# A change to a kernel

A Trainium2 kernel in Tile for eight cores. Each change is traced through the code before it is run; then its result is given, and at the end why.

## The inputs

From the reference program:

~~~python
D_MODEL = 1024
BATCH = 1
SEQ = 1024
DEPTH = 2
FOX_HEADS = 8
FOX_HEAD_DIM = 64
FOX_WIDTH = FOX_HEADS * FOX_HEAD_DIM
RET_HEADS = 4
RET_HEAD_DIM = 128
RET_WIDTH = RET_HEADS * RET_HEAD_DIM
MIX_WIDTH = FOX_WIDTH + RET_WIDTH
IN_COLS = 3 * FOX_WIDTH + FOX_HEADS + 4 * RET_WIDTH
D_FF = 4 * D_MODEL
Q_BLOCK = 128
RET_CHUNK = 128
ROPE_BASE = 10000.0
LN_EPS = 1e-5
GN_EPS = 1e-5
DEEPNORM_ALPHA = (2 * DEPTH) ** 0.25
DEEPNORM_BETA = (8 * DEPTH) ** -0.25
kernel_name = "fox_retention_hybrid_deepnorm"
SPLITS = [FOX_WIDTH, 2 * FOX_WIDTH, 3 * FOX_WIDTH, 3 * FOX_WIDTH + FOX_HEADS,
          3 * FOX_WIDTH + FOX_HEADS + RET_WIDTH, 3 * FOX_WIDTH + FOX_HEADS + 2 * RET_WIDTH,
          3 * FOX_WIDTH + FOX_HEADS + 3 * RET_WIDTH]
_drawn_inputs = setup_float32
def setup_float32(seed: int = 0) -> dict:
    key = jax.random.key(0)
    ks = jax.random.split(key, 12)
    f32 = jnp.float32
    x = jax.random.normal(ks[0], (BATCH, SEQ, D_MODEL), f32)
    w_in = jax.random.normal(ks[1], (DEPTH, D_MODEL, IN_COLS), f32) * D_MODEL ** -0.5
    col = jnp.arange(IN_COLS)
    is_value = (((col >= SPLITS[1]) & (col < SPLITS[2]))
                | ((col >= SPLITS[5]) & (col < SPLITS[6])))
    w_in = w_in * jnp.where(is_value, DEEPNORM_BETA, 1.0).astype(f32)
    w_out = jax.random.normal(ks[2], (DEPTH, MIX_WIDTH, D_MODEL), f32) * (MIX_WIDTH ** -0.5 * DEEPNORM_BETA)
    w_ff1 = jax.random.normal(ks[3], (DEPTH, D_MODEL, D_FF), f32) * (D_MODEL ** -0.5 * DEEPNORM_BETA)
    w_ff2 = jax.random.normal(ks[4], (DEPTH, D_FF, D_MODEL), f32) * (D_FF ** -0.5 * DEEPNORM_BETA)
    ln1_g = 1.0 + 0.02 * jax.random.normal(ks[5], (DEPTH, D_MODEL), f32)
    ln1_b = 0.02 * jax.random.normal(ks[6], (DEPTH, D_MODEL), f32)
    ln2_g = 1.0 + 0.02 * jax.random.normal(ks[7], (DEPTH, D_MODEL), f32)
    ln2_b = 0.02 * jax.random.normal(ks[8], (DEPTH, D_MODEL), f32)
    b_forget = jax.random.uniform(ks[9], (DEPTH, FOX_HEADS), f32, 1.0, 5.0)
    ret_gn_g = 1.0 + 0.02 * jax.random.normal(ks[10], (DEPTH, RET_HEADS, RET_HEAD_DIM), f32)
    return {"x": x, "w_in": w_in, "w_out": w_out, "w_ff1": w_ff1, "w_ff2": w_ff2,
            "ln1_g": ln1_g, "ln1_b": ln1_b, "ln2_g": ln2_g, "ln2_b": ln2_b,
            "b_forget": b_forget, "ret_gn_g": ret_gn_g}
def setup_float32(seed=0):
    import zlib
    import numpy as np
    out = dict(_drawn_inputs(seed))
    spreads = {}
    factors = {'ret_gn_g': 8.0}
    for name, (base, spread) in spreads.items():
        noise = np.random.default_rng([zlib.crc32(name.encode()), seed]).standard_normal(out[name].shape)
        drawn = base * np.exp(spread * noise) if base else spread * noise
        out[name] = __import__('jax').numpy.asarray(drawn.astype(out[name].dtype))
    for name, factor in factors.items():
        out[name] = (out[name] * factor).astype(out[name].dtype)
    return out
def setup_inputs():
    return {k: jnp.asarray(v).astype(jnp.bfloat16) for k, v in setup_float32(0).items()}
~~~

## The kernel

This version passes the check below. Parts that the changes do not touch are left out, as marked.

~~~python
import ml_dtypes
import numpy as np
import concourse.bass as bass
from concourse import mybir
from concourse.libnrt import PhysicalAddress
from concourse.replica_groups import get_dma_mask_from_physical, logical_to_physical_core_id
BF = mybir.dt.bfloat16
F32 = mybir.dt.float32
ALU = mybir.AluOpType
ACT = mybir.ActivationFunctionType
AX = mybir.AxisListType
G = [list(range(8))]
ALPHA = 4.0 ** 0.25
EPS = 1e-5
CORD = (0, 2, 1, 3)
KORD = (0, 1, 4, 5, 2, 3, 6, 7)
CORES = ("core_a", "core_b", "hbm")
def input_shard_spec():
    return {"x": (None, CORES, None)}
def _tables():
    inv = 10000.0 ** (-np.arange(64, dtype=np.float64) / 64)
    t = np.arange(1024, dtype=np.float64)
    ang = t[:, None] * inv[None, :]
    rope = np.concatenate([np.cos(ang), np.cos(ang), -np.sin(ang), np.sin(ang)], 1)
    lg = np.log(1.0 - 2.0 ** (-5.0 - np.arange(4)))[None, :]
    dec = np.concatenate([np.exp(lg * t[:, None]), np.exp(-lg * t[:, None]) * 128.0 ** -0.5], 1)
    return rope.reshape(8, 128, 256).astype(ml_dtypes.bfloat16), dec.reshape(8, 128, 8).astype(np.float32)
def kernel(tc, ins, outs):
# ... lines 29 to 44 left out
    with ExitStack() as es:
        cst = es.enter_context(tc.tile_pool(name="cst", bufs=1))
        wp = es.enter_context(tc.tile_pool(name="wp", bufs=1))
        ffp = es.enter_context(tc.tile_pool(name="ffp", bufs=9))
        act = es.enter_context(tc.tile_pool(name="act", bufs=1))
        wk = es.enter_context(tc.tile_pool(name="wk", bufs=2))
        sm = es.enter_context(tc.tile_pool(name="sm", bufs=4))
        ps = es.enter_context(tc.tile_pool(name="ps", bufs=4, space=bass.MemoryType.PSUM))
        big = es.enter_context(tc.tile_pool(name="big", bufs=2, space=bass.MemoryType.PSUM))
        es.enter_context(tc.manual_schedule(engines={mybir.EngineType.PE, mybir.EngineType.SP, mybir.EngineType.Activation, mybir.EngineType.DVE}))
        x_nat = act.tile([128, 1024], BF, name="Sm")
        nc.sync.dma_start(out=x_nat[:], in_=ins["x"][0])
        pid = nc.sync.partition_id()
        def mm(o, a, b, start, stop):
            nc.tensor.matmul(o, a, b, start=start, stop=stop, skip_group_check=True)
        DEP = mybir.DependencyInfo(mybir.DependencyClass.Sync, mybir.DependencyReason.DATA)
        def after(inst, prior):
            tc.add_manual_dep(inst.ins, prior.ins.name, DEP, reason="stream order")
        stream = []
        def wdma(out, in_, first=None):
            i = nc.sync.dma_start(out=out, in_=in_)
            if first is not None:
                after(i, first)
            if len(stream) >= 9:
                after(i, stream[-4])
            stream.append(i)
            return i
        identt = cst.tile([128, 128], BF, name="identt")
        ident = identt[:]
        nc.scalar.dma_start(out=ident, in_=sq_d[0])
        nc.scalar.preload_act_table_set("natural_log_exp_and_others")
        wz = cst.tile([128, 512], BF, name="wz")
        nc.vector.memset(wz[:], 0.0)
        def load_vf(l):
            w = ins["w_in"]
            wvf = wp.tile([128, 8, 129], BF, name="wvf")
            def cols(start, n):
                return w[l, :, bass.ds(start, n)].rearrange("(k p) n -> p k n", p=128)
            wdma(wvf[:, :, 0:64], cols(pid * 64 + 1024, 64))
            wdma(wvf[:, :, 65:129], cols(pid * 64 + 2568, 64))
            wdma(wvf[:, :, 64:65], cols(pid + 1536, 1))
            return wvf
        def load_qk(l, first=None):
            w = ins["w_in"]
            wqk = wp.tile([128, 8, 128], BF, name="wqk")
            for i in range(2):
                wdma(wqk[:, :, i * 64:i * 64 + 64],
                     w[l, :, bass.ds(pid * 64 + 512 * i, 64)].rearrange("(k p) n -> p k n", p=128), first)
            return wqk
        def load_rqk(l, first=None):
            w = ins["w_in"]
            wrqk = [wp.tile([128, 1024], BF, name=f"wrqk{k}") for k in range(8)]
            for k in range(8):
                wdma(wrqk[k][:], w[l, k * 128:(k + 1) * 128, 1544:2568], first if k == 0 else None)
            return wrqk
        def load_rg(l):
            wrg = wp.tile([128, 8, 512], BF, name="wrg")
            for c in range(4):
                wdma(wrg[:, c * 2:c * 2 + 2, :], ins["w_in"][l, c * 256:(c + 1) * 256, 3080:3592].rearrange("(k p) n -> p k n", p=128))
            return wrg
        def load_out(l):
            gn = wp.tile([128, 512], BF, name="gn")
            wdma(gn[:], ins["ret_gn_g"][l].rearrange("h d -> (h d)").unsqueeze(0).to_broadcast([128, 512]))
            wo = [wp.tile([128, 1024], BF, name=f"wo{k}") for k in range(8)]
            for k in range(8):
                wdma(wo[k][:], ins["w_out"][l, k * 128:(k + 1) * 128, :])
            return wo, gn
        def load_w1(l, c, first=None):
            t = ffp.tile([128, 8, 512], BF, name="wff")
            for h in range(4):
                wdma(t[:, 2 * h:2 * h + 2, :], ins["w_ff1"][l, h * 256:(h + 1) * 256, c * 512:(c + 1) * 512].rearrange("(k p) n -> p k n", p=128),
                     first if h == 0 else None)
            return t
        def load_w2(l, c):
            t = ffp.tile([128, 4, 1024], BF, name="wff")
            for h in range(4):
                r = c * 512 + h * 128
                wdma(t[:, h, :], ins["w_ff2"][l, r:r + 128, :])
            return t
        qa = cst.tile([128, 1024], BF, name="qa")
        ka = cst.tile([128, 1024], BF, name="ka")
        epst = cst.tile([128, 1], F32, name="epst")
# ... lines 127 to 131 left out
        tab = cst.tile([128, 256], BF, name="tab")
        dec = cst.tile([128, 8], F32, name="dec")
        rtab = cst.tile([128, 2, 8, 128], BF, name="rtab")
        lfp = [cst.tile([128, 16], F32, name=f"lfp{i}") for i in range(4)]
# ... lines 136 to 139 left out
        bfg = cst.tile([128, 2], BF, name="bfg")
# ... lines 141 to 143 left out
        def warm(n):
            t = big.tile([128, 1024], F32, name="big")
            for _ in range(n):
                mm(t[:, 0:512], wz[:, 0:128], wz[:], True, True)
        warm(5)
        xT = [wk.tile([128, 2, 128], BF, name=f"xT{c}") for c in range(4)]
        for c in range(4):
            tp = ps.tile([128, 2, 128], BF, name="ps")
# ... lines 152 to 155 left out
        cs = cst.tile([128, 3, 128], BF, name="cs")
        maskneg, mask01, identa = (cs[:, i, :] for i in range(3))
        tri = cst.tile([128, 2, 128], F32, name="tri")
        lnrow = cst.tile([64, 128], BF, name="lnrow")
# ... lines 160 to 169 left out
        wrg = load_rg(0)
        wo, gn = load_out(0)
        w1s = ffp.tile([128, 8, 512], BF, name="wff")
        w2s = ffp.tile([128, 4, 1024], BF, name="wff")
        for h in range(4):
            wdma(w1s[:, 2 * h:2 * h + 2, :], ins["w_ff1"][0, h * 256:(h + 1) * 256, bass.ds(pid * 512, 512)].rearrange("(k p) n -> p k n", p=128))
        for h in range(4):
            wdma(w2s[:, h, :], ins["w_ff2"][0, bass.ds(pid * 512 + h * 128, 128), :])
        w1, w2 = [], []
        lnp = cst.tile([128, 64], F32, name="lnp")
        def ln_stats(yh):
            st = sm.tile([128, 2, 6], F32, name="lnst")
            for hf in range(2):
                nc.vector.bn_stats(st[:, hf, :], yh[hf])
            mv = sm.tile([128, 2], F32, name="lnmv")
            nc.vector.bn_aggr(mv[:], st[:].rearrange("p a b -> p (a b)"))
            rstd = sm.tile([128, 1], F32, name="lnr")
            nc.scalar.activation(rstd[:], mv[:, 1:2], ACT.Ln, bias=epst[:])
            nc.scalar.activation(rstd[:], rstd[:], ACT.Exp, scale=-0.5)
            nmr = sm.tile([128, 1], F32, name="lnn")
            nc.vector.scalar_tensor_tensor(nmr[:], mv[:, 0:1], -1.0, rstd[:], ALU.mult, ALU.mult)
            return mv, rstd, nmr
        def ln_T(yh, gi, bi):
            mv, rstd, nmr = ln_stats(yh)
            xh = [wk.tile([128, 256], BF, name=f"xh{c}") for c in range(4)]
            warm(6)
            for c in range(4):
                src = yh[c // 2][:, c % 2 * 256:c % 2 * 256 + 256]
                if c < 2:
                    nc.vector.tensor_scalar(xh[c][:], src, mv[:, 0:1], rstd[:], ALU.subtract, ALU.mult)
                else:
                    nc.scalar.activation(xh[c][:], src, ACT.Identity, bias=nmr[:], scale=rstd[:])
            xo = [wk.tile([128, 2, 128], BF, name=f"xT{c}") for c in range(4)]
            for c in CORD:
                tp = ps.tile([128, 2, 128], BF, name="ps")
                for j in range(2):
                    nc.tensor.transpose(tp[:, j, :], xh[c][:, j * 128:(j + 1) * 128], ident)
                for j in range(2):
                    k = c * 2 + j
                    if c >= 2:
                        nc.scalar.activation(xo[c][:, j, :], tp[:, j, :], ACT.Identity,
                                             bias=lnp[:, bi + k:bi + k + 1], scale=lnp[:, gi + k:gi + k + 1])
                    else:
                        nc.vector.tensor_scalar(xo[c][:, j, :], tp[:, j, :], lnp[:, gi + k:gi + k + 1],
                                                lnp[:, bi + k:bi + k + 1], ALU.mult, ALU.add)
            return xo
        def residual(yh, xt):
            for k in range(8):
                mm(yh[k // 4][:, k % 4 * 128:(k % 4 + 1) * 128], xt[k // 2][:, k % 2, :], identa, k % 4 == 0, False)
        for l in range(2):
            xg = [act.tile([128, 8, 2, 128], BF, name=f"xg{c}") for c in range(4)]
            rcv = act.tile([128, 8, 384], BF, name="rcv")
            rrecv = act.tile([128, 8, 64], BF, name="rrecv")
            frecv = act.tile([128, 8, 64], BF, name="frecv")
            ccs = ExitStack()
            cc = ccs.enter_context(tc.collective(
                replica_groups=G, shared_outs=[t[:] for t in (*xg, rcv, rrecv, frecv)], sems=7))
            def a2a(n, dst, src):
                inc = cc.remote_dma_broadcast_einops(dst[:], src[:], remote_sem=cc.sems[n], rearrange="R p S f -> S p R f")
                cc.wait_inc(cc.sems[n], inc, acquire=[dst[:]])
            for c in CORD:
# ... lines 231 to 236 left out
            rs = [act.tile([128, 512], BF, name=f"rs{h}") for h in range(2)]
            rot = act.tile([128, 4, 128], BF, name="rot0")
            snd = act.tile([128, 8, 384], BF, name="snd")
            s4 = snd[:].rearrange("p (h two) c -> p h two c", two=2)
            if l == 0:
                for i in range(2):
                    nc.vector.tensor_tensor(rtab[:, i, :, :], tab[:, i * 128:(i + 1) * 128].unsqueeze(1).to_broadcast([128, 8, 128]),
                                            dec[:].unsqueeze(2).to_broadcast([128, 8, 128]), ALU.mult)
            rp = []
            def rqk(ks):
                if not rp:
                    rp.extend(ps.tile([128, 512], F32, name="ps") for _ in range(2))
                for k in ks:
                    for h in range(2):
                        mm(rp[h][:], xT[k // 2][:, k % 2, :], wrqk[k][:, h * 512:(h + 1) * 512], k == 0, k == 7)
            def rope():
                v3 = lambda t: t.rearrange("p (g d) -> p g d", d=128)
                for h in range(2):
                    nc.scalar.copy(rs[h][:], rp[h][:])
                    t1 = act.tile([128, 512], BF, name=f"rt{2 * h}")
                    t2 = act.tile([128, 512], BF, name=f"rt{2 * h + 1}")
                    cos, sin = (rtab[:, i, 4 * h:4 * h + 4, :] for i in range(2))
                    sv, tv = v3(rs[h][:]), v3(t2[:])
                    nc.vector.tensor_tensor(tv[:, :, 0:64], sv[:, :, 64:128], sin[:, :, 0:64], ALU.mult)
                    nc.vector.tensor_tensor(tv[:, :, 64:128], sv[:, :, 0:64], sin[:, :, 64:128], ALU.mult)
                    nc.vector.tensor_tensor(v3(t1[:]), sv, cos, ALU.mult)
                    nc.vector.tensor_tensor(rot[:] if h == 0 else s4[:, :, 0, 256:384], v3(t1[:]), tv, ALU.add)
            def rope_T(h):
                rt = ps.tile([128, 4, 128], BF, name="ps")
                for g in range(4):
                    nc.tensor.transpose(rt[:, g, :], rot[:, g, :] if h == 0 else s4[:, g, 0, 256:384], ident)
                for d in range(2):
                    (nc.scalar.copy if h == 0 else nc.vector.tensor_copy)(s4[:, :, d, h * 128:(h + 1) * 128], rt[:])
                if h == 1:
                    nc.vector.tensor_copy(s4[:, :, 1, 256:384], s4[:, :, 0, 256:384])
                    a2a(4, rcv, snd)
            rgt = []
            box = {}
            def rg_part(ks):
                if not rgt:
                    rgt.append(ps.tile([128, 512], F32, name="ps"))
                rg = rgt[0]
                for k in ks:
                    mm(rg[:], xT[k // 2][:, k % 2, :], wrg[:, k, :], k == 0, k == 7)
                if ks[-1] == 7:
                    rgr = act.tile([128, 512], BF, name="rs0")
                    nc.scalar.copy(rgr[:], rg[:])
                    rgt.append(rgr)
            def gating():
                rgs = act.tile([128, 512], BF, name="rs1")
                nc.vector.tensor_scalar(rgs[:], rgt[1][:], -80.0, None, ALU.max)
                ge = act.tile([128, 512], F32, name="ge")
                sg = act.tile([128, 512], BF, name="sg")
                nc.scalar.activation(ge[:], rgs[:], ACT.Exp, scale=-1.0)
                nc.scalar.activation(ge[:], ge[:], ACT.Ln, bias=1.0)
                nc.scalar.activation(sg[:], ge[:], ACT.Exp, scale=-1.0)
                rgg = act.tile([128, 512], BF, name="rt0")
                nc.vector.tensor_tensor(rgg[:], rgs[:], gn[:], ALU.mult)
                gate = wk.tile([128, 512], BF, name="gate")
                box["gate"] = lambda: nc.vector.tensor_tensor(gate[:], sg[:], rgg[:], ALU.mult)
                rgt.append(gate)
            if l == 1:
                rqk(range(8))
                rope()
            vfA = big.tile([128, 2, 512], F32, name="big")
            vfB = big.tile([128, 2, 512], F32, name="big")
            qkh = [ps.tile([128, 512], F32, name="ps") for _ in range(2)]
            def qk_k(k):
                for hf in range(2):
                    mm(qkh[hf][:], wqk[:, k, :], xg[k // 2][:, hf * 4:hf * 4 + 4, k % 2, :], k == 0, k == 7)
            for k in KORD:
                for t in range(8):
                    vt, b = ((vfA, t // 3) if t < 6 else (vfB, 0))
                    mm(vt[:, b, t % 3 * 129:(t % 3 + 1) * 129], xg[k // 2][:, t, k % 2, :], wvf[:, k, :],
                       k == 0 and t % 3 == 0, k == 7)
                if l == 0 and k in (1, 3, 5):
# ... lines 313 to 319 left out
            z = sm.tile([128, 8], F32, name="z")
# ... lines 321 to 324 left out
            za = sm.tile([128, 8], F32, name="za")
# ... lines 326 to 328 left out
            V = act.tile([128, 8, 129], BF, name="V")
            nc.scalar.copy(V[:, 0:6, :].rearrange("p (b j) c -> p b j c", j=3), va)
            nc.vector.tensor_copy(V[:, 6:8, :], vb)
            nc.vector.memset(V[:, 6:8, 64:65], 1.0)
            lf = lfp[0][:, 8:16]
            nc.vector.scalar_tensor_tensor(lf, z[:], 0.0, za[:], ALU.min, ALU.subtract)
            for n, (a, b) in enumerate(((1, 2), (0, 2), (0, 4))):
                nc.vector.tensor_tensor(lfp[n + 1][:, 8:16], lfp[n][:, 8 - a:16 - a], lfp[n][:, 8 - b:16 - b], ALU.add)
            nc.vector.memset(V[:, 0:6, 64:65], 1.0)
            if l == 0:
                rqk(range(6))
            cpt = big.tile([128, 1024], F32, name="big")
            cps = cpt[:, 0:8]
            mm(cps, tri[:, 0, :], lf, True, False)
            if l == 0:
                rqk(range(6, 7))
            mm(cps, tri[:, 1, :], lfp[3][:, 8:16], False, True)
            nc.vector.tensor_copy(ka[0:64, 512:1024], qkh[1][64:128, :])
            nc.scalar.activation(qa[0:64, 512:1024], qkh[1][0:64, :], ACT.Copy, scale=0.125)
            nc.scalar.copy(ka[0:64, 0:512], qkh[0][64:128, :])
            cn = sm.tile([128, 8], F32, name="cn")
            csp = sm.tile([128, 8, 3], BF, name="csp")
            nc.vector.tensor_scalar(csp[:, :, 0], cps, -1.0, None, ALU.mult)
            nc.vector.scalar_tensor_tensor(cn[:], cps, -1.0, csp[:, :, 0], ALU.mult, ALU.subtract)
            nc.vector.tensor_copy(csp[:, :, 1], cn[:])
            nc.vector.tensor_tensor(csp[:, :, 2], cn[:], csp[:, :, 1], ALU.subtract)
            nc.scalar.activation(qa[0:64, 0:512], qkh[0][0:64, :], ACT.Copy, scale=0.125)
            if l == 0:
                rqk(range(7, 8))
            else:
                rg_part(range(6))
            cr = big.tile([128, 1024], F32, name="big")
            for j in range(8):
                mm(cr[0:3, j * 128:(j + 1) * 128], csp[:, j, :], ident, True, True)
            nc.vector.tensor_copy(ka[64:67, 0:512], cr[0:3, 0:512])
            nc.scalar.copy(ka[64:67, 512:1024], cr[0:3, 512:1024])
            if l == 0:
                rope()
            Sm = act.tile([128, 8, 128], BF, name="Sm")
            ips = []
            def ret_inner():
                for hf in range(2):
                    ip = ps.tile([128, 4, 128], F32, name="ps")
                    for j in range(4):
                        n = hf * 4 + j
                        mm(ip[:, j, :], rcv[:, n, 128:256], rcv[:, n, 0:128], True, True)
                    ips.append(ip)
            def ret_mask():
                for hf in range(2):
                    nc.vector.tensor_tensor(Sm[:, hf * 4:hf * 4 + 4, :], ips[hf][:], mask01.unsqueeze(1).to_broadcast([128, 4, 128]), ALU.mult)
            def ret_states():
                stp = ps.tile([128, 7, 64], F32, name="ps")
                for n in range(7):
                    for m in range(n + 1):
                        mm(stp[:, n, :], rcv[:, m, 256:384], V[:, m, 65:129], m == 0, m == n)
                st = act.tile([128, 7, 64], BF, name="st")
                nc.scalar.copy(st[:], stp[:])
                return st
            def ret_out(st):
                ro = ps.tile([128, 8, 64], F32, name="ps")
                for n in range(8):
                    mm(ro[:, n, :], Sm[:, n, :], V[:, n, 65:129], True, n == 0)
                    if n:
                        mm(ro[:, n, :], rcv[:, n, 0:128], st[:, n - 1, :], False, True)
                rsend = act.tile([128, 8, 64], BF, name="rsend")
                nc.vector.tensor_copy(rsend[:], ro[:])
                a2a(5, rrecv, rsend)
            def ret_center():
                gst = sm.tile([128, 4, 6], F32, name="gst")
                gmv = sm.tile([128, 4, 2], F32, name="gmv")
                rv = rrecv[:].rearrange("p (h a) b -> p h (a b)", a=2)
                for h in range(4):
                    nc.vector.bn_stats(gst[:, h, :], rv[:, h, :])
                for h in range(4):
                    nc.vector.bn_aggr(gmv[:, h, :], gst[:, h, :])
                rn = wk.tile([128, 4, 128], BF, name="rn")
                nc.vector.tensor_tensor(rn[:], rv, gmv[:, :, 0:1].to_broadcast([128, 4, 128]), ALU.subtract)
                grs = sm.tile([128, 4], F32, name="grs")
                nc.scalar.activation(grs[:], gmv[:, :, 1], ACT.Ln, bias=epst[:])
                nc.scalar.activation(grs[:], grs[:], ACT.Exp, scale=-0.5)
                return rn, grs
            def ret_scale(rn, grs):
                gv = rgt[2][:].rearrange("p (h d) -> p h d", d=128)
                nc.vector.tensor_tensor(gv, gv, grs[:].unsqueeze(2).to_broadcast([128, 4, 128]), ALU.mult)
                nc.vector.tensor_tensor(rn[:], rn[:], gv, ALU.mult)
                return rn[:].rearrange("p h d -> p (h d)")
            fsend = act.tile([128, 8, 64], BF, name="fsend")
            Ss, PTs = {}, {}
            def f_scores(i, S, o, last=True):
                n = (i + 1) * 128
                for b0 in range(0, n, 512):
                    b1 = min(n, b0 + 512)
                    mm(S[:, o + b0:o + b1], qa[0:96, i * 128:(i + 1) * 128], ka[0:96, b0:b1], True, b1 < n)
                mm(S[:, o + n - 128:o + n], ident, maskneg, False, True)
            def f_max(i, S, o):
                nm = sm.tile([128, 1], BF, name=f"nm{i % 4}")
                nc.vector.tensor_reduce(nm[:], S[:, o:o + (i + 1) * 128], AX.X, ALU.max, negate=True)
                Ss[i] = (S, nm)
            def f_big(i):
                S = big.tile([128, 1024], F32, name="big")
                f_scores(i, S, 0)
                f_max(i, S, 0)
            def f_row(i):
                S, nm = Ss[i]
                mm(S[0:1, 0:128], nm[:], ident, True, True)
                (nc.scalar.copy if i == 7 else nc.vector.tensor_copy)(qa[96:97, i * 128:(i + 1) * 128], S[0:1, 0:128])
            def f_probs(pairs):
                T = ps.tile([128, 4, 128], F32, name="ps")
                PT = wk.tile([128, 4, 128], BF, name=f"PT{len(PTs) % 8 // 4}{len(PTs) % 2}")
                for n, (i, j) in enumerate(pairs):
                    mm(T[:, n, :], ka[:, j * 128:(j + 1) * 128], qa[:, i * 128:(i + 1) * 128], n == 0, j < i)
                    if j == i:
                        mm(T[:, n, :], maskneg, ident, False, True)
                    PTs[i, j] = PT[:, n, :]
                return nc.scalar.activation(PT[:, 0:len(pairs), :], T[:, 0:len(pairs), :], ACT.Exp)
            def f_pv(f, i):
                for j in range(i + 1):
                    mm(f[:, i % 4, :], PTs[i, j], V[:, j, 0:65], j == 0, j == i)
            def f_norm(f, h):
                rinv = sm.tile([128, 4], F32, name="rinv")
                nc.vector.reciprocal(rinv[:], f[:, :, 64])
                nc.vector.tensor_tensor(fsend[:, h:h + 4, :], f[:, :, 0:64], rinv[:].unsqueeze(2).to_broadcast([128, 4, 64]), ALU.mult)
            f_big(7)
            if l == 0:
                f_big(6)
                rg_part(range(4))
                rope_T(0)
                f_row(7)
                rope_T(1)
            else:
                ret_inner()
                ret_mask()
                f_big(6)
                rg_part(range(6, 8))
                f_row(7)
            for i in (7, 6, 5, 4):
                f_probs([(i, j) for j in range(4)])
                lastp = f_probs([(i, j) for j in range(4, i + 1)])
                if i == 6:
                    foh = ps.tile([128, 4, 65], F32, name="ps")
# ... lines 469 to 472 left out
                if i > 5:
                    f_big(i - 2)
                elif i == 5:
                    SA = big.tile([128, 1024], F32, name="big")
                    for b, o in ((3, 0), (2, 512), (0, 896)):
                        f_scores(b, SA, o)
                    for b, o in ((3, 0), (2, 512), (0, 896)):
                        f_max(b, SA, o)
                else:
                    gating()
                    SB = big.tile([128, 1024], F32, name="big")
                    f_scores(1, SB, 0)
                    f_max(1, SB, 0)
                if l == 0:
                    if i == 6:
                        rg_part(range(4, 8))
                    if i == 4:
                        ret_inner()
                elif i == 7:
                    box["st"] = ret_states()
                elif i == 6:
                    ret_out(box["st"])
            for b in (3, 2, 0, 1):
                mm(SB[0:1, 512 + b * 128:640 + b * 128], Ss[b][1][:], ident, True, True)
            nc.vector.tensor_copy(qa[96:97, 256:512], SB[0:1, 768:1024])
            nc.scalar.copy(qa[96:97, 0:256], SB[0:1, 512:768])
            f_pv(foh, 4)
            if l == 0:
                box["st"] = ret_states()
            f_norm(foh, 4)
            if l == 0:
                ret_mask()
# ... lines 505 to 507 left out
            if l == 0:
                ret_out(box["st"])
            box["gate"]()
            if l == 1:
                rnc = ret_center()
            fol = ps.tile([128, 4, 65], F32, name="ps")
# ... lines 514 to 518 left out
            if l == 0:
                tpl = ps.tile([128, 64], BF, name="ps")
                nc.tensor.transpose(tpl[:], lnrow[:], ident[0:64, 0:64])
                nc.vector.tensor_copy(lnp[:], tpl[:])
                xg = [act.tile([128, 8, 2, 128], BF, name=f"xg{c}") for c in range(4)]
                frt = [ffp.tile([128, 2, 8, 256], BF, name="wff") for _ in range(2)]
# ... lines 525 to 528 left out
            else:
                fg = [act.tile([128, 8, 256], BF, name=f"xg{c}") for c in range(4)]
                for t in fg:
                    nc.gpsimd.memset(t[:], 0.0)
                c2 = ExitStack()
                cc2 = c2.enter_context(tc.collective(replica_groups=G, shared_outs=[t[:] for t in fg], sems=4))
            yh = [ps.tile([128, 512], F32, name="ps")[:] for _ in range(2)]
            residual(yh, xT)
            warm(6)
            def out_part(part, src, last):
                mts = []
                for g in range(2):
                    tp = ps.tile([128, 2, 128], BF, name="ps")
                    for j in range(2):
                        nc.tensor.transpose(tp[:, j, :], src[:, (g * 2 + j) * 128:(g * 2 + j + 1) * 128], ident)
                    mt = act.tile([128, 2, 128], BF, name=f"mT{part}{g}")
                    (nc.scalar.copy if g or not last else nc.vector.tensor_copy)(mt[:], tp[:])
                    mts.append(mt)
                for hf in range(2):
                    for j in range(4):
                        mm(yh[hf], mts[j // 2][:, j % 2, :], wo[part * 4 + j][:, hf * 512:(hf + 1) * 512],
                           False, last and j == 3)
            fsrc = frecv[:].rearrange("p a b -> p (a b)")
            rn = ret_scale(*(ret_center() if l == 0 else rnc))
            if l == 0:
                out_part(0, fsrc, False)
                out_part(1, rn, True)
            else:
                out_part(1, rn, False)
                out_part(0, fsrc, True)
            x1T = ln_T(yh, l * 8, 16 + l * 8)
            if l == 0:
# ... lines 561 to 569 left out
                hA = [[ps.tile([128, 512], F32, name="ps") for _ in range(2)] for _ in range(2)]
                hB = [big.tile([128, 2, 512], F32, name="big") for _ in range(2)]
                hacc = [[(hA[j][t][:] if j < 2 else hB[j - 2][:, t, :]) for t in range(2)] for j in range(4)]
                def up(k, j, t):
                    mm(hacc[j][t], w1s[:, k, j * 128:(j + 1) * 128], xg[k // 2][:, t * 4:t * 4 + 4, k % 2, :], k == 0, k == 7)
# ... lines 575 to 578 left out
                hT = [act.tile([128, 4, 512], BF, name=n) for n in ("snd", "rcv")]
# ... lines 580 to 583 left out
                for t in range(2):
                    for j in range(4):
                        hr = wk.tile([128, 512], BF, name="hr")
                        nc.scalar.activation(hr[:], hacc[j][t], ACT.Relu)
                        nc.vector.tensor_tensor(hT[t][:, j, :], hr[:], hr[:], ALU.mult)
                fst = [ffp.tile([128, 2, 8, 256], BF, name="wff") for _ in range(2)]
                w1 = [load_w1(1, c) for c in range(3)]
                fsnd = [fst[c // 2][:, c % 2, :, :] for c in range(4)]
                def down(c):
                    t = fsnd[c]
                    for b in range(4):
                        dp = ps.tile([128, 2, 256], F32, name="ps")
                        for i in range(2):
                            blk = b * 2 + i
                            for j in range(4):
                                mm(dp[:, i, :], hT[blk // 4][:, j, blk % 4 * 128:(blk % 4 + 1) * 128],
                                   w2s[:, j, c * 256:(c + 1) * 256], i == 0 and j == 0, j == 3)
                        (nc.scalar.copy if b % 2 else nc.vector.tensor_copy)(t[:, b * 2:b * 2 + 2, :], dp[:])
                y2 = []
                def fold(c):
                    if not y2:
                        yb = big.tile([128, 2, 512], F32, name="big")
                        y2.extend([yb[:, 0, :], yb[:, 1, :]])
                        residual(y2, x1T)
                    for r in range(8):
                        mm(y2[c // 2][:, c % 2 * 256:(c % 2 + 1) * 256], ident, frcv[c][:, r, :], False, r == 7)
                for c in range(4):
                    down(c)
                    inc = cc2.remote_dma_broadcast_einops(
                        frcv[c], fsnd[c], remote_sem=cc2.sems[4 + c], rearrange="R p S f -> S p R f")
                    cc2.wait_inc(cc2.sems[4 + c], inc, acquire=[frcv[c]])
                    if c:
                        fold(c - 1)
                fold(3)
                c2.close()
                xT = ln_T(y2, 32, 48)
                continue
            w2 += [load_w2(l, c) for c in range(1, 8)]
            hT = [act.tile([128, 16, 128], BF, name=n) for n in ("snd", "rcv")]
            for c in range(8):
                hp = ps.tile([128, 4, 128], F32, name="ps")
                pairs = [(j, k) for k in KORD for j in range(4)] if c == 0 else \
                    [(j, k) for j in range(4) for k in range(8)]
                for n, (j, k) in enumerate(pairs):
                    mm(hp[:, j, :], w1[c][:, k, j * 128:(j + 1) * 128], x1T[k // 2][:, k % 2, :], n == 0, n == 31)
                hr = wk.tile([128, 4, 128], BF, name="hr")
                nc.scalar.activation(hr[:], hp[:], ACT.Relu)
                nc.vector.tensor_tensor(hT[c // 4][:, c % 4 * 4:c % 4 * 4 + 4, :], hr[:], hr[:], ALU.mult)
            y2 = [ps.tile([128, 512], F32, name="ps")[:] for _ in range(2)]
            residual(y2, x1T)
            order = [(c, kk, hf) for c in range(6) for kk in range(4) for hf in range(2)]
            order += [(c, kk, hf) for hf in range(2) for c in (6, 7) for kk in range(4)]
            for c, kk, hf in order:
                mm(y2[hf], hT[c // 4][:, c % 4 * 4 + kk, :], w2[c][:, kk, hf * 512:(hf + 1) * 512],
                   False, c == 7 and kk == 3)
            gb = [act.tile([128, 1024], BF, name="Sm"), act.tile([128, 1032], BF, name="V")[:, 0:1024]]
            for i, nme in enumerate(("ln2_g", "ln2_b")):
                nc.scalar.dma_start(out=gb[i][:, :], in_=ins[nme][1:2, :].to_broadcast([128, 1024]))
            mv, rstd, nmr = ln_stats(y2)
            fin = [act.tile([128, 256], BF, name=f"rt{c}") for c in range(4)]
            xh = [act.tile([128, 256], F32, name=n) for n in ("fx0", "fx1", "fx2", "ge")]
            cols = [slice(c * 256, (c + 1) * 256) for c in range(4)]
            for c in range(2):
                nc.vector.scalar_tensor_tensor(xh[c][:], y2[0][:, cols[c]], mv[:, 0:1], gb[0][:, cols[c]], ALU.subtract, ALU.mult)
            for c in range(2, 4):
                nc.scalar.activation(xh[c][:], y2[1][:, cols[c - 2]], ACT.Identity, bias=nmr[:], scale=rstd[:])
            for c in range(2):
                nc.vector.scalar_tensor_tensor(fin[c][:], xh[c][:], rstd[:], gb[1][:, cols[c]], ALU.mult, ALU.add)
            for c in range(2, 4):
                nc.vector.tensor_tensor(xh[c][:], xh[c][:], gb[0][:, cols[c]], ALU.mult)
                nc.vector.tensor_tensor(fin[c][:], xh[c][:], gb[1][:, cols[c]], ALU.add)
            for arm in tc.SwitchCoreId([mybir.EngineType.Pool], n=128):
                me = arm.logical % 8
# ... lines 657 to 673 left out
~~~

## The check

Each version is built for the chip and then run in the instruction-level simulator with its race detector on. The run must end, and the outputs must be finite and agree with the reference within bounds. A version can fail by a data race, a semaphore race, a deadlock, NaN or inf, wrong values, a read of memory that it has not written, or a refusal by the build. The simulator fills memory that was never written with NaN and refuses most reads of bytes that still belong to an earlier tile. Tile gives a tile its slot at its first write; tiles of one tag take their slots in the order in which the code first writes them, while other ready work may be reordered; a deadlock over slots is found when the kernel is built.

## Change 1, to the kernel above

~~~diff
--- before.py
+++ after.py
@@ -177,24 +177,34 @@
             wdma(w2s[:, h, :], ins["w_ff2"][0, bass.ds(pid * 512 + h * 128, 128), :])
         w1, w2 = [], []
         lnp = cst.tile([128, 64], F32, name="lnp")
-        def ln_stats(yh):
-            st = sm.tile([128, 2, 6], F32, name="lnst")
-            for hf in range(2):
-                nc.vector.bn_stats(st[:, hf, :], yh[hf])
+        class Rows:
+            def __init__(self):
+                h = big.tile([128, 1024], F32, name="big")
+                self.parts = [h[:, 0:512]] + [ps.tile([128, 256], F32, name="ps")[:] for _ in range(2)]
+            def cols(self, a, n):
+                if a < 512:
+                    return self.parts[0][:, a:a + n]
+                return self.parts[a // 256 - 1][:, a % 256:a % 256 + n]
+        def ln_piece(st, i, ap):
+            nc.vector.bn_stats(st[:, i, :], ap)
+        def ln_stats(y, st, todo):
+            for i in todo:
+                ln_piece(st, i, y.parts[i])
             mv = sm.tile([128, 2], F32, name="lnmv")
             nc.vector.bn_aggr(mv[:], st[:].rearrange("p a b -> p (a b)"))
             rstd = sm.tile([128, 1], F32, name="lnr")
-            nc.scalar.activation(rstd[:], mv[:, 1:2], ACT.Ln, bias=epst[:])
-            nc.scalar.activation(rstd[:], rstd[:], ACT.Exp, scale=-0.5)
+            nc.gpsimd.tensor_scalar(rstd[:], mv[:, 1:2], EPS, -0.5, ALU.add, ALU.pow)
             nmr = sm.tile([128, 1], F32, name="lnn")
             nc.vector.scalar_tensor_tensor(nmr[:], mv[:, 0:1], -1.0, rstd[:], ALU.mult, ALU.mult)
             return mv, rstd, nmr
-        def ln_T(yh, gi, bi):
-            mv, rstd, nmr = ln_stats(yh)
+        def new_stats():
+            return sm.tile([128, 3, 6], F32, name="lnst")
+        def ln_T(y, gi, bi, st=None, todo=(0, 1, 2)):
+            mv, rstd, nmr = ln_stats(y, st if st is not None else new_stats(), todo)
             xh = [wk.tile([128, 256], BF, name=f"xh{c}") for c in range(4)]
-            warm(6)
-            for c in range(4):
-                src = yh[c // 2][:, c % 2 * 256:c % 2 * 256 + 256]
+            warm(4)
+            for c in CORD:
+                src = y.cols(c * 256, 256)
                 if c < 2:
                     nc.vector.tensor_scalar(xh[c][:], src, mv[:, 0:1], rstd[:], ALU.subtract, ALU.mult)
                 else:
@@ -213,9 +223,9 @@
                         nc.vector.tensor_scalar(xo[c][:, j, :], tp[:, j, :], lnp[:, gi + k:gi + k + 1],
                                                 lnp[:, bi + k:bi + k + 1], ALU.mult, ALU.add)
             return xo
-        def residual(yh, xt):
-            for k in range(8):
-                mm(yh[k // 4][:, k % 4 * 128:(k % 4 + 1) * 128], xt[k // 2][:, k % 2, :], identa, k % 4 == 0, False)
+        def residual(y, xt, ks=range(8)):
+            for k in ks:
+                mm(y.cols(k * 128, 128), xt[k // 2][:, k % 2, :], identa, k in (0, 4, 6), False)
         for l in range(2):
             xg = [act.tile([128, 8, 2, 128], BF, name=f"xg{c}") for c in range(4)]
             rcv = act.tile([128, 8, 384], BF, name="rcv")
@@ -249,10 +259,12 @@
                 for k in ks:
                     for h in range(2):
                         mm(rp[h][:], xT[k // 2][:, k % 2, :], wrqk[k][:, h * 512:(h + 1) * 512], k == 0, k == 7)
+            def rope_evac():
+                for h in range(2):
+                    nc.scalar.copy(rs[h][:], rp[h][:])
             def rope():
                 v3 = lambda t: t.rearrange("p (g d) -> p g d", d=128)
                 for h in range(2):
-                    nc.scalar.copy(rs[h][:], rp[h][:])
                     t1 = act.tile([128, 512], BF, name=f"rt{2 * h}")
                     t2 = act.tile([128, 512], BF, name=f"rt{2 * h + 1}")
                     cos, sin = (rtab[:, i, 4 * h:4 * h + 4, :] for i in range(2))
@@ -282,21 +294,25 @@
                     rgr = act.tile([128, 512], BF, name="rs0")
                     nc.scalar.copy(rgr[:], rg[:])
                     rgt.append(rgr)
-            def gating():
-                rgs = act.tile([128, 512], BF, name="rs1")
-                nc.vector.tensor_scalar(rgs[:], rgt[1][:], -80.0, None, ALU.max)
-                ge = act.tile([128, 512], F32, name="ge")
-                sg = act.tile([128, 512], BF, name="sg")
-                nc.scalar.activation(ge[:], rgs[:], ACT.Exp, scale=-1.0)
-                nc.scalar.activation(ge[:], ge[:], ACT.Ln, bias=1.0)
-                nc.scalar.activation(sg[:], ge[:], ACT.Exp, scale=-1.0)
-                rgg = act.tile([128, 512], BF, name="rt0")
-                nc.vector.tensor_tensor(rgg[:], rgs[:], gn[:], ALU.mult)
-                gate = wk.tile([128, 512], BF, name="gate")
-                box["gate"] = lambda: nc.vector.tensor_tensor(gate[:], sg[:], rgg[:], ALU.mult)
-                rgt.append(gate)
+            def gating(step):
+                if step == 0:
+                    box["rgs"] = act.tile([128, 512], BF, name="rs1")
+                    box["rgg"] = act.tile([128, 512], BF, name="rt0")
+                    nc.vector.tensor_scalar(box["rgs"][:], rgt[1][:], -80.0, None, ALU.max)
+                    nc.vector.tensor_tensor(box["rgg"][:], box["rgs"][:], gn[:], ALU.mult)
+                elif step == 1:
+                    ge = act.tile([128, 512], F32, name="ge")
+                    box["sg"] = act.tile([128, 512], BF, name="sg")
+                    nc.scalar.activation(ge[:], box["rgs"][:], ACT.Exp, scale=-1.0)
+                    nc.scalar.activation(ge[:], ge[:], ACT.Ln, bias=1.0)
+                    nc.scalar.activation(box["sg"][:], ge[:], ACT.Exp, scale=-1.0)
+                else:
+                    gate = wk.tile([128, 512], BF, name="gate")
+                    nc.vector.tensor_tensor(gate[:], box["sg"][:], box["rgg"][:], ALU.mult)
+                    rgt.append(gate)
             if l == 1:
                 rqk(range(8))
+                rope_evac()
                 rope()
             vfA = big.tile([128, 2, 512], F32, name="big")
             vfB = big.tile([128, 2, 512], F32, name="big")
@@ -336,12 +352,12 @@
                 nc.vector.tensor_tensor(lfp[n + 1][:, 8:16], lfp[n][:, 8 - a:16 - a], lfp[n][:, 8 - b:16 - b], ALU.add)
             nc.vector.memset(V[:, 0:6, 64:65], 1.0)
             if l == 0:
-                rqk(range(6))
+                rqk(range(4))
             cpt = big.tile([128, 1024], F32, name="big")
             cps = cpt[:, 0:8]
             mm(cps, tri[:, 0, :], lf, True, False)
             if l == 0:
-                rqk(range(6, 7))
+                rqk(range(4, 5))
             mm(cps, tri[:, 1, :], lfp[3][:, 8:16], False, True)
             nc.vector.tensor_copy(ka[0:64, 512:1024], qkh[1][64:128, :])
             nc.scalar.activation(qa[0:64, 512:1024], qkh[1][0:64, :], ACT.Copy, scale=0.125)
@@ -354,7 +370,8 @@
             nc.vector.tensor_tensor(csp[:, :, 2], cn[:], csp[:, :, 1], ALU.subtract)
             nc.scalar.activation(qa[0:64, 0:512], qkh[0][0:64, :], ACT.Copy, scale=0.125)
             if l == 0:
-                rqk(range(7, 8))
+                rqk(range(5, 8))
+                rope_evac()
             else:
                 rg_part(range(6))
             cr = big.tile([128, 1024], F32, name="big")
@@ -450,11 +467,14 @@
                 nc.vector.tensor_tensor(fsend[:, h:h + 4, :], f[:, :, 0:64], rinv[:].unsqueeze(2).to_broadcast([128, 4, 64]), ALU.mult)
             f_big(7)
             if l == 0:
-                f_big(6)
+                S6 = big.tile([128, 1024], F32, name="big")
+                f_scores(6, S6, 0)
                 rg_part(range(4))
                 rope_T(0)
+                rg_part(range(4, 8))
                 f_row(7)
                 rope_T(1)
+                f_max(6, S6, 0)
             else:
                 ret_inner()
                 ret_mask()
@@ -479,35 +499,38 @@
                     for b, o in ((3, 0), (2, 512), (0, 896)):
                         f_max(b, SA, o)
                 else:
-                    gating()
                     SB = big.tile([128, 1024], F32, name="big")
                     f_scores(1, SB, 0)
                     f_max(1, SB, 0)
+                    if l == 1:
+                        gating(1)
+                if i == 6:
+                    gating(0)
                 if l == 0:
-                    if i == 6:
-                        rg_part(range(4, 8))
-                    if i == 4:
+                    if i == 5:
                         ret_inner()
+                    elif i == 4:
+                        ret_mask()
+                        box["st"] = ret_states()
                 elif i == 7:
                     box["st"] = ret_states()
                 elif i == 6:
                     ret_out(box["st"])
-            for b in (3, 2, 0, 1):
-                mm(SB[0:1, 512 + b * 128:640 + b * 128], Ss[b][1][:], ident, True, True)
-            nc.vector.tensor_copy(qa[96:97, 256:512], SB[0:1, 768:1024])
+            for b in (3, 2, 1, 0):
+                S, o = (SA, b * 128 - 256) if b > 1 else (SB, 512 + b * 128)
+                mm(S[0:1, o:o + 128], Ss[b][1][:], ident, True, True)
+            nc.vector.tensor_copy(qa[96:97, 256:512], SA[0:1, 0:256])
             nc.scalar.copy(qa[96:97, 0:256], SB[0:1, 512:768])
             f_pv(foh, 4)
             if l == 0:
-                box["st"] = ret_states()
+                ret_out(box["st"])
             f_norm(foh, 4)
-            if l == 0:
-                ret_mask()
             f_probs([(3, j) for j in range(4)])
             f_probs([(2, 0), (2, 1), (2, 2), (0, 0)])
             f_probs([(1, 0), (1, 1)])
             if l == 0:
-                ret_out(box["st"])
-            box["gate"]()
+                gating(1)
+            gating(2)
             if l == 1:
                 rnc = ret_center()
             fol = ps.tile([128, 4, 65], F32, name="ps")
@@ -532,9 +555,9 @@
                     nc.gpsimd.memset(t[:], 0.0)
                 c2 = ExitStack()
                 cc2 = c2.enter_context(tc.collective(replica_groups=G, shared_outs=[t[:] for t in fg], sems=4))
-            yh = [ps.tile([128, 512], F32, name="ps")[:] for _ in range(2)]
+            yh = Rows()
             residual(yh, xT)
-            warm(6)
+            warm(4)
             def out_part(part, src, last):
                 mts = []
                 for g in range(2):
@@ -544,9 +567,9 @@
                     mt = act.tile([128, 2, 128], BF, name=f"mT{part}{g}")
                     (nc.scalar.copy if g or not last else nc.vector.tensor_copy)(mt[:], tp[:])
                     mts.append(mt)
-                for hf in range(2):
+                for a, n in ((0, 512), (512, 256), (768, 256)):
                     for j in range(4):
-                        mm(yh[hf], mts[j // 2][:, j % 2, :], wo[part * 4 + j][:, hf * 512:(hf + 1) * 512],
+                        mm(yh.cols(a, n), mts[j // 2][:, j % 2, :], wo[part * 4 + j][:, a:a + n],
                            False, last and j == 3)
             fsrc = frecv[:].rearrange("p a b -> p (a b)")
             rn = ret_scale(*(ret_center() if l == 0 else rnc))
@@ -598,25 +621,39 @@
                             for j in range(4):
                                 mm(dp[:, i, :], hT[blk // 4][:, j, blk % 4 * 128:(blk % 4 + 1) * 128],
                                    w2s[:, j, c * 256:(c + 1) * 256], i == 0 and j == 0, j == 3)
-                        (nc.scalar.copy if b % 2 else nc.vector.tensor_copy)(t[:, b * 2:b * 2 + 2, :], dp[:])
-                y2 = []
+                        (nc.vector.tensor_copy if c in (0, 3) and b % 2 == 0 else nc.scalar.copy)(t[:, b * 2:b * 2 + 2, :], dp[:])
+                class Sums:
+                    def __init__(self):
+                        self.parts = [act.tile([128, 512], F32, name="ge")[:]]
+                    cols = Rows.cols
+                y2 = Sums()
+                st2 = new_stats()
                 def fold(c):
-                    if not y2:
-                        yb = big.tile([128, 2, 512], F32, name="big")
-                        y2.extend([yb[:, 0, :], yb[:, 1, :]])
-                        residual(y2, x1T)
                     for r in range(8):
-                        mm(y2[c // 2][:, c % 2 * 256:(c % 2 + 1) * 256], ident, frcv[c][:, r, :], False, r == 7)
+                        mm(y2.parts[c - 1], ident, frcv[c][:, r, :], False, r == 7)
+                def add(c):
+                    acc = wk.tile([128, 256], F32, name="gate")
+                    nc.vector.tensor_reduce(acc[:], frcv[c].rearrange("p r f -> p f r"), AX.X, ALU.add)
+                    nc.vector.tensor_tensor(y2.parts[0][:, c * 256:(c + 1) * 256], acc[:], yr[:, c * 256:(c + 1) * 256], ALU.add)
                 for c in range(4):
                     down(c)
                     inc = cc2.remote_dma_broadcast_einops(
                         frcv[c], fsnd[c], remote_sem=cc2.sems[4 + c], rearrange="R p S f -> S p R f")
                     cc2.wait_inc(cc2.sems[4 + c], inc, acquire=[frcv[c]])
-                    if c:
-                        fold(c - 1)
-                fold(3)
+                    if c == 0:
+                        yr = big.tile([128, 1024], F32, name="big")[:, 0:512]
+                        for k in range(4):
+                            mm(yr[:, k * 128:(k + 1) * 128], x1T[k // 2][:, k % 2, :], identa, k == 0, k == 3)
+                    elif c < 3:
+                        add(c - 1)
+                ln_piece(st2, 0, y2.parts[0])
+                for c in (2, 3):
+                    y2.parts.append(ps.tile([128, 256], F32, name="ps")[:])
+                    residual(y2, x1T, (2 * c, 2 * c + 1))
+                    fold(c)
+                    ln_piece(st2, c - 1, y2.parts[c - 1])
                 c2.close()
-                xT = ln_T(y2, 32, 48)
+                xT = ln_T(y2, 32, 48, st2, ())
                 continue
             w2 += [load_w2(l, c) for c in range(1, 8)]
             hT = [act.tile([128, 16, 128], BF, name=n) for n in ("snd", "rcv")]
@@ -629,24 +666,25 @@
                 hr = wk.tile([128, 4, 128], BF, name="hr")
                 nc.scalar.activation(hr[:], hp[:], ACT.Relu)
                 nc.vector.tensor_tensor(hT[c // 4][:, c % 4 * 4:c % 4 * 4 + 4, :], hr[:], hr[:], ALU.mult)
-            y2 = [ps.tile([128, 512], F32, name="ps")[:] for _ in range(2)]
+            y2 = Rows()
             residual(y2, x1T)
-            order = [(c, kk, hf) for c in range(6) for kk in range(4) for hf in range(2)]
-            order += [(c, kk, hf) for hf in range(2) for c in (6, 7) for kk in range(4)]
-            for c, kk, hf in order:
-                mm(y2[hf], hT[c // 4][:, c % 4 * 4 + kk, :], w2[c][:, kk, hf * 512:(hf + 1) * 512],
+            parts = ((0, 512), (512, 256), (768, 256))
+            order = [(c, kk, p) for c in range(6) for kk in range(4) for p in parts]
+            order += [(c, kk, p) for p in parts for c in (6, 7) for kk in range(4)]
+            for c, kk, (a, n) in order:
+                mm(y2.cols(a, n), hT[c // 4][:, c % 4 * 4 + kk, :], w2[c][:, kk, a:a + n],
                    False, c == 7 and kk == 3)
             gb = [act.tile([128, 1024], BF, name="Sm"), act.tile([128, 1032], BF, name="V")[:, 0:1024]]
             for i, nme in enumerate(("ln2_g", "ln2_b")):
                 nc.scalar.dma_start(out=gb[i][:, :], in_=ins[nme][1:2, :].to_broadcast([128, 1024]))
-            mv, rstd, nmr = ln_stats(y2)
+            mv, rstd, nmr = ln_stats(y2, new_stats(), (0, 1, 2))
             fin = [act.tile([128, 256], BF, name=f"rt{c}") for c in range(4)]
             xh = [act.tile([128, 256], F32, name=n) for n in ("fx0", "fx1", "fx2", "ge")]
             cols = [slice(c * 256, (c + 1) * 256) for c in range(4)]
             for c in range(2):
-                nc.vector.scalar_tensor_tensor(xh[c][:], y2[0][:, cols[c]], mv[:, 0:1], gb[0][:, cols[c]], ALU.subtract, ALU.mult)
+                nc.vector.scalar_tensor_tensor(xh[c][:], y2.cols(c * 256, 256), mv[:, 0:1], gb[0][:, cols[c]], ALU.subtract, ALU.mult)
             for c in range(2, 4):
-                nc.scalar.activation(xh[c][:], y2[1][:, cols[c - 2]], ACT.Identity, bias=nmr[:], scale=rstd[:])
+                nc.scalar.activation(xh[c][:], y2.cols(c * 256, 256), ACT.Identity, bias=nmr[:], scale=rstd[:])
             for c in range(2):
                 nc.vector.scalar_tensor_tensor(fin[c][:], xh[c][:], rstd[:], gb[1][:, cols[c]], ALU.mult, ALU.add)
             for c in range(2, 4):
~~~

### Trace

1. The hunks in order.
 - `Rows`: one `big` tile (columns 0:512 used) plus two `ps` tiles of [128,256]. `ln_stats` takes three pieces; `rstd` moves to Pool; `lnst` becomes [128,3,6]; `warm(4)`.
 - `residual`: `y.cols`, with start at k in (0, 4, 6).
 - `rope_evac` is split from `rope` (tags rs0, rs1). `gating` becomes three steps (rs1, rt0, ge, sg, gate).
 - Layer-0 `rqk` ranges become 0-3, 4, 5-7.
 - `f_max(6)` moves after `rope_T(1)`, and `rg_part(4..8)` moves before `f_row(7)`.
 - Layer-0 `ret_inner` moves to i == 5, `ret_mask` and `ret_states` to i == 4. Row maxima for blocks 3 and 2 go into `SA`, 1 and 0 into `SB`.
 - `out_part` writes three column parts.
 - Layer-0 FF2: `Sums` (tag ge, SBUF), `add`, `yr` (big), and folds into two `ps` tiles.
 - Final layer: `Rows` and three-part matmuls.

2. `Rows.cols` indices. a=512 gives 512//256-1 = 1, offset 0; a=640 gives part 1, offset 128; a=768 gives part 2; a=896 gives part 2, offset 128. `cols(256,256)` stays in part 0. The pieces (0,512), (512,256), (768,256) each lie in one tile and in one bank. Do the start flags suit? k=0 opens part 0, k=4 part 1, k=6 part 2, and k=1,2,3,5,7 land on untouched columns of the opened bank. The Trainium skill's page on PSUM says that a first matmul clears the bits of the whole bank and that a later one overwrites where the bit is clear. So each column gets its residual, and `out_part` with start False adds. Correct.

3. Statistics. Pieces of 512, 256 and 256 fill `st[:, 0..2, :]`, aggregated as 18 values. Are unequal pieces weighted correctly? Six values for each piece would hold counts beside the moments, so weighting by count is natural, but the Trainium skill does not say. This is a residual risk for wrong values. All three rows are written before the `bn_aggr`: with `todo=(0,1,2)`, or in layer 0 FF2 by `ln_piece(st2, 0, ...)` and `ln_piece(st2, c - 1, ...)` for c=2,3.

4. `nc.gpsimd.tensor_scalar(rstd[:], mv[:, 1:2], EPS, -0.5, ALU.add, ALU.pow)`: both operands are in SBUF, so Pool's lack of PSUM access does not matter. The value is (var+eps)^-0.5, as before. Whether Pool takes `pow` is not stated; that leaves a small risk of refusal. The consumers on DVE and Activation are ordered through the tile `rstd`.

5. The `big` slots (two of them). In the passing part the order is cpt, cr, S7, S6, S5, S4, SA, SB; now `yh`'s tile follows, then two `warm` tiles. Can the `yh` tile starve? It takes SA's slot, freed after `nc.vector.tensor_copy(qa[96:97, 256:512], SA[0:1, 0:256])`, which precedes it. The first `warm` takes SB's slot, freed by the scalar copy. The second `warm`, in `ln_T`, reuses the first one's slot, since only PE wrote it. hB needs both slots, and the last reads of `yh` are the `xh` operations inside `ln_T`, earlier in program order. No cycle.

6. The `ps` slots (four). Layer 0, start: two `qkh`, two `rp`. The `qkh` copies and `rope_evac` free all four before `rg_part(range(4))`. Then rg takes one and `rope_T(0)` another; `rg_part(range(4, 8))` finishes rg and the scalar copy frees it. At i=5, `foh` holds one and the two `ip` tiles hold two. At i=4 does `f_probs` still go through? One slot rotates: T for j 0..3, its Exp frees it, then T for j=4. Neither Exp depends on `ret_mask`. After that `ret_mask` frees two slots and `stp` fits; `ro` comes once `st` is copied. Lines 469 to 472 are left out, but they belong to the `foh` flow and the row flow that already existed. No deadlock appears.

7. Rows in `SA` and `SB`. b=3: o=128; b=2: o=0; b=1: o=640; b=0: o=512. The copy of `SA[0:1, 0:256]` to qa columns 256:512 gives block 2 then block 3. `SB[0:1, 512:768]` to 0:256 gives block 0 then block 1. Are scores destroyed too early? SA columns 0:512 hold block 3's scores, whose `f_max(3)` produced the very `nm` that the first matmul loads. `SB` bank 1 held no scores, as block 1 uses columns 0:256. Closed.

8. `f_max(6)` late: `Ss[6]` is set before the loop, and `f_row(7)` needs only `Ss[7]`. DVE runs the two `rope_T(1)` copies before `f_max(6)`; PE's transposes for them need `rope` and a slot, neither of which waits on block 6. Closed.

9. `rope_evac`: k runs 0-3, 4, 5-7, so k=7 stops each group before the copies. `rs0` is next written by `rgr`, after `rope` read it; in layer 0 `rope()` precedes `rg_part(range(4, 8))`, in layer 1 it precedes `rg_part(range(6, 8))`. `rgs` takes rs1 at i=6, after `rope`. `rgg` takes rt0 after `rope`'s t1 and is read in `gating(2)`; no other rt0 tile is first written between.

10. `gating` order. Step 0 at i=6 reads `rgt[1]`, appended in both layers before the loop. Step 1 runs at i=4 in layer 1 and after the last `f_probs` in layer 0; step 2 follows both and appends `rgt[2]` before `ret_scale`. `gn` is read earlier, ordered against its load by the tile.

11. Layer-0 retention. `ret_inner` at i=5 reads `rcv`, which `a2a(4, rcv, snd)` acquires in `rope_T(1)`, before the loop. `Sm` is written by `ret_mask` before `ret_out`; `st` is written before `ret_out` as well. The send of `rcv` does not wait on any peer's `ret_inner`, so PE waiting there closes no cycle between cores.

12. FF2 in layer 0. c=0: `down(0)`, send, then `yr` takes a `big` slot freed by the Relu reads of hB; k=0 starts and k=1..3 fill other columns. c=1: `add(0)`; c=2: `add(1)`; c=3: none. Then c=2,3 append parts 1 and 2, `residual` with (4,5) and (6,7), and `fold` accumulates 8 blocks into `parts[c - 1]`. All 1024 columns are summed exactly once.

13. `add` operands: `frcv[c]` as p f r, reduced along r into fp32 `acc` in SBUF, then `acc` plus `yr`: one PSUM input, as the PSUM page of the Trainium skill requires. `acc` is 256×4 = 1024 bytes, the same as the `gate` tile of 512×2, so the tag does not grow. Layer 0's `gate` was last read in `ret_scale`. `parts[0]` reuses ge after `gating(1)`'s reads, and layer 1's ge comes after `ln_T` reads it.

14. DVE order there: `add(1)` waits for all cores' send 1, then come `down(3)`'s even copies. Send 1 depends on `down(1)`, copied on Activation. Could a core's `add` block its own earlier send? `down(1)` and `down(2)` use `nc.scalar.copy` for every b, so no.

15. Final layer: `order` covers c 0..5 with the part innermost, then each part's c 6,7; the stop comes at c=7, kk=3. `cols(c * 256, 256)` gives part 0 for c=0,1 and parts 1 and 2 for c=2,3. Each VectorE instruction reads at most one PSUM tensor. `Rows` needs one `big` slot and two `ps` slots, available once the `hp` tiles are read by the Relus.

16. Forecast: no fault is established. The riskiest new access is `add`'s read of `frcv[c]` on DVE; it is closed by `cc2.wait_inc(..., acquire=[frcv[c]])`, issued an iteration earlier. What remains is the weighting of unequal statistics pieces and Pool's `pow`, both unstated. The version is expected to pass.

Verdict before the run: it passes the check (chance of passing: 77 in 100).

### Result

The version was refused by the build.

~~~text
AssertionError: tensor_scalar on nc.gpsimd: op0=add and op1=pow must each be one of bypass, add, subtract, mult, max, min, is_equal, is_gt, is_ge, is_le, is_lt, the Pool engine's TENSOR_SCALAR op set (neuron-cc: NCC_IXCG966 "Instruction engine check failed (Pool)"; a bit-vector op pair is a Vector-engine-only form there, NCC_IBIR766). not_equal and the bit-vector ops run on nc.vector.tensor_scalar; divide, pow, mod and abs_max on neither engine's tensor_scalar
~~~

## Trying a fix

Step 4 named this risk: whether Pool takes `pow`. The message refuses `op1=pow` in the `rstd` line of `ln_stats`, and bars it from `nc.vector.tensor_scalar` too. The repair must compute (var + EPS)^-0.5 elsewhere; the Ln and Exp activations with `epst` do so. No other printed line uses `pow`.

~~~diff
--- before.py
+++ after.py
@@ -194,5 +194,6 @@
             nc.vector.bn_aggr(mv[:], st[:].rearrange("p a b -> p (a b)"))
             rstd = sm.tile([128, 1], F32, name="lnr")
-            nc.gpsimd.tensor_scalar(rstd[:], mv[:, 1:2], EPS, -0.5, ALU.add, ALU.pow)
+            nc.scalar.activation(rstd[:], mv[:, 1:2], ACT.Ln, bias=epst[:])
+            nc.scalar.activation(rstd[:], rstd[:], ACT.Exp, scale=-0.5)
             nmr = sm.tile([128, 1], F32, name="lnn")
             nc.vector.scalar_tensor_tensor(nmr[:], mv[:, 0:1], -1.0, rstd[:], ALU.mult, ALU.mult)
~~~

The refused form is gone, and Ln then Exp on Activation is the pair that the passing version ran with the same `epst`. `mv` comes from DVE before it and `nmr` on DVE follows it, so no cycle arises and no tile is added. What remains is a fault that the early refusal hid: slot order in the `big` and `ps` pools, the unequal statistics pieces, or the new `add` reads. None is visible in the printed code. Chance of passing: 79 in 100.

The patched version passed the check.

The run confirms that the `pow` instruction was the only fault the check finds; the patched version was not run on a chip. The patch cures the fault and gives up one part of the change, the move of `rstd` to Pool. The lines that fill `epst` are left out, so that it holds `EPS` is inferred from its use in the passing version. The new slot order and the `add` reads passed only as part of the whole.

## Why change 1 failed

The rule that decides is an engine's op set: each ALU op of a Pool `tensor_scalar` has to be in the set that the message lists, wherever the operands lie. It comes from the message. Before the change `ln_stats` asked for no power: two ScalarE activations, `ACT.Ln` and `ACT.Exp`, formed the inverse square root as exp(-0.5·ln(var + eps)).

On a chip. The build refuses this version, so no program exists and nothing reaches a chip.

The trace in hindsight. Step 4 went wrong. It checked that both operands lie in SBUF and that the value matches, then wrote "Whether Pool takes `pow` is not stated; that leaves a small risk of refusal." An unproven operation was treated as probably legal, and step 16 carried it as a leftover beside the forecast of a pass. The line prints the engine and both ops, so Pool's `tensor_scalar` op set was the question to settle. The passing code was a hint only: it computes both inverse square roots, in `ln_stats` and `ret_center`, by Ln and Exp on ScalarE, and nowhere in the printed lines uses `pow`.

Step 3's doubt about weighting pieces of 512, 256 and 256 is answered in simulation: the patched version keeps those pieces and meets the bounds.

Step 7 says that `f_max(3)` produced "the very `nm` that the first matmul loads". That holds, since the order is `(3, 2, 1, 0)`.

Step 8 speaks of "the two `rope_T(1)` copies" on DVE. With `h == 1` the code issues three there: two that read the transposes in `rt`, and one from `s4[:, :, 0, 256:384]` to `s4[:, :, 1, 256:384]`. The third waits on nothing of block 6 either, so the step's conclusion stands.

To carry over. When a change moves arithmetic to another engine's `tensor_scalar`, check each ALU op against that engine's op set as well as the operands' memory; `pow` is accepted by neither Pool's nor VectorE's `tensor_scalar`.
